# A change to a kernel

A Trainium2 kernel in Tile. Each change is traced through the code before it is run; then its result is given, and at the end why.

## The inputs

From the reference program:

~~~python
D_MODEL = 1024
BATCH = 1
SEQ = 1024
DEPTH = 1
CHUNK = 64
N_META = 16
Q_BLOCK = 128
N_PAD = Q_BLOCK - N_META
PREFIX = N_PAD + N_META
MIX_WIDTH = D_MODEL
RET_HEADS = 4
RET_DV = (MIX_WIDTH // 2) // RET_HEADS
RET_DK = RET_DV // 2
FOX_HEADS = 8
FOX_DH = (MIX_WIDTH // 2) // FOX_HEADS
D_FF = 2816
CONV_W = 3
ROPE_BASE = 10000.0
EPS = 1e-6
NEG = -1e30
RET_QK = RET_HEADS * RET_DK
RET_V = RET_HEADS * RET_DV
FOX_W = FOX_HEADS * FOX_DH
SPLIT_POINTS = (RET_QK, 2 * RET_QK, 2 * RET_QK + RET_V, 2 * RET_QK + 2 * RET_V,
                2 * RET_QK + 2 * RET_V + FOX_W, 2 * RET_QK + 2 * RET_V + 2 * FOX_W,
                2 * RET_QK + 2 * RET_V + 3 * FOX_W)
IN_WIDTH = 2 * RET_QK + 2 * RET_V + 3 * FOX_W + FOX_HEADS
kernel_name = "hymba_retention_fox_convffn_block"
_drawn_inputs = setup_inputs
def setup_inputs(seed: int = 0) -> dict:
    key = jax.random.key(seed)
    ks = jax.random.split(key, 13)
    f32 = jnp.float32
    return {
        "x": jax.random.normal(ks[0], (BATCH, SEQ, D_MODEL), f32),
        "meta_tokens": jax.random.normal(ks[1], (N_META, D_MODEL), f32),
        "attn_norm_g": 1.0 + 0.02 * jax.random.normal(ks[2], (DEPTH, D_MODEL), f32),
        "w_in": jax.random.normal(ks[3], (DEPTH, D_MODEL, IN_WIDTH), f32) * D_MODEL ** -0.5,
        "fox_forget_b": jax.random.uniform(ks[4], (DEPTH, FOX_HEADS), f32, 1.0, 5.0),
        "ret_norm_g": 1.0 + 0.02 * jax.random.normal(ks[5], (DEPTH, RET_V), f32),
        "w_out": jax.random.normal(ks[6], (DEPTH, MIX_WIDTH, D_MODEL), f32) * MIX_WIDTH ** -0.5,
        "ffn_norm_g": 1.0 + 0.02 * jax.random.normal(ks[7], (DEPTH, D_MODEL), f32),
        "w_up": jax.random.normal(ks[8], (DEPTH, D_MODEL, 2 * D_FF), f32) * D_MODEL ** -0.5,
        "conv_w": jax.random.normal(ks[9], (DEPTH, CONV_W, D_FF), f32) * CONV_W ** -0.5,
        "conv_b": 0.02 * jax.random.normal(ks[10], (DEPTH, D_FF), f32),
        "w_down": jax.random.normal(ks[11], (DEPTH, D_FF, D_MODEL), f32) * D_FF ** -0.5,
        "final_norm_g": 1.0 + 0.02 * jax.random.normal(ks[12], (D_MODEL,), f32),
    }
def setup_inputs(seed=0):
    import zlib
    import numpy as np
    out = dict(_drawn_inputs(seed))
    spreads = {}
    factors = {'attn_norm_g': 2.919,
     'ret_norm_g': 6.514,
     'ffn_norm_g': 4.136,
     'conv_b': 6.086,
     'final_norm_g': 2.891}
    for name, (base, spread) in spreads.items():
        noise = np.random.default_rng([zlib.crc32(name.encode()), seed]).standard_normal(out[name].shape)
        drawn = base * np.exp(spread * noise) if base else spread * noise
        out[name] = __import__('jax').numpy.asarray(drawn.astype(out[name].dtype))
    for name, factor in factors.items():
        out[name] = (out[name] * factor).astype(out[name].dtype)
    return out
~~~

## The kernel

This version passes the check below. Parts that the changes do not touch are left out, as marked.

~~~python
from contextlib import ExitStack, nullcontext
import numpy as np
import concourse.bass as bass
import concourse.tile as tile
from concourse import mybir
from concourse.bass import bass_isa
from concourse._compat import with_exitstack
F32 = mybir.dt.float32
F32R = mybir.dt.float32r
AF = mybir.ActivationFunctionType
ALU = mybir.AluOpType
PSUM = bass.MemoryType.PSUM
DRAM = bass.MemoryType.DRAM
P = 128
NM = 16
NF = 1024
NT = NM + NF
Q0 = 14
NQ = NT - Q0
KT = 8
NH_R = 4
NH_F = 8
NFT = 22
EPS = 1e-6
NEG = -1e30
CH_Q = [(0, 342), (342, 342), (684, 342)]
CX_T = [(0, 272), (272, 256), (528, 256), (784, 256)]
CX_Q = [(0, 258), (258, 256), (514, 256), (770, 256)]
TT = [(0, NM)] + [(NM + P * j, P) for j in range(8)]
KTILES = [(P * j, min(P, NT - P * j)) for j in range(9)]
S_AG, S_FG, S_LG, S_RG = 0, 8, 16, 24
S_CW, S_CB, S_FB, S_END = 28, 94, 116, 124
FX = {}
# ... lines 34 to 41 left out
RVW = [520, 512]
CHUNKS = [(14, 242), (256, 256), (512, 256), (768, 272)]
CW = 272
XG = [0, NM + 256, NM+512, NM+768, NT]
XT = [0, 3, 5, 7, 9]
RVE = "dve"
GL = [0, 0, 1, 1]
W1 = [1, 1, 1, 1, 1, 1, 1, 1]
XB = 4
RV = 3
LW = [[max(0, q + n - max(q, P * j)) for j in range(9) if P * j < q + n] for q, n in CHUNKS]
GRP = 2
NATIVE = (2, 3)
NA = 6
NB_ = 0
RB = 2
AHEAD = 1
ND = CHUNKS[3][0] - Q0
GP = 3
WARM = 9
WAB = 2
W0P = 3
NM_ = 2
SCALE = [[], [], [0, 1], [4, 5]]
SC6 = 1
SCP = 0
FIN = 1
FCH = [(0, 512), (512, 256), (768, 256)]
@with_exitstack
def tile_hymba_block(ctx, tc, xt, xn, wrv0, wrv1, wft, wout, wup, wdn, small, cst, rope, dtab, out):
    nc = tc.nc
    act, dve, pool, pe, sp = nc.scalar, nc.vector, nc.gpsimd, nc.tensor, nc.sync
    def f(t):
        return t.bitcast(F32)
    def mk(es, name, bufs=1, **kw):
        return es.enter_context(tc.tile_pool(name=name, bufs=bufs, reuse_waits="tile", **kw))
    cp = mk(ctx, "const")
    dr = ctx.enter_context(tc.tile_pool(name="dram", bufs=1, space=DRAM))
    eps_ = ExitStack()
    pj = mk(eps_, "psj", 3, space=PSUM)
    pq = mk(eps_, "psq", 3, space=PSUM)
    pv = mk(eps_, "psv", 2, space=PSUM)
    names = {id(pj): "psj", id(pq): "psq", id(pv): "psv"}
    mix_d = [dr.tile([P, NQ], F32, name=f"mix{k}") for k in range(KT)]
    def bank(pl):
        n = names[id(pl)]
        return pl.tile([P, 512], F32, tag=n, name=n)
    sm = cp.tile([P, S_END], F32, name="sm")
    idf = cp.tile([P, P], F32, name="idf")
    idr = cp.tile([P, P], F32R, name="idr")
    ones = cp.tile([P, 1], F32, name="ones")
    epsc = cp.tile([P, 1], F32, name="epsc")
    msk = cp.tile([P, P], F32R, name="msk")
    c_d = dr.tile([3, 9 * NH_F * P], F32, name="c_d")
    rts = [cp.tile([P, 9], F32, name=f"rts{i}") for i in range(len(XG) - 1)]
    r9 = cp.tile([P, 9], F32, name="r9")
    rT = cp.tile([9, P], F32, name="rT")
    def split(hi, lo, src, eng_lo):
        act.copy(hi, src)
        eng_lo.tensor_tensor(lo, src, f(hi), op=ALU.subtract)
    def rstd(d, n, src, scale, pl):
        pc, fc = (104, 10) if n == NT else (114, 9)
        ps = bank(pl)
        for c in range(fc):
            pe.matmul(ps[:pc, c:c + 1], lhsT=src[:, c::fc], rhs=ones, start=True, stop=True)
        r = cp.tile([P, 10], F32, tag="rst", name="rst", bufs=2)
        act.activation(r[:pc, :fc], ps[:pc, :fc], AF.Sqrt, bias=epsc[:pc], scale=scale)
        dve.reciprocal(r[:pc, :fc], r[:pc, :fc])
        sp.dma_start(d.rearrange("o (p c) -> (o p) c", c=fc), r[:pc, :fc])
# ... lines 111 to 113 left out
    def xbuf(ci, name):
        return xp.tile([P, KT * 272 if ci == 0 else 2 * NQ], F32R, tag="x0" if ci == 0 else "xc", name=name,
                       bufs=2 if ci == 0 else 6)
    xc = [[xbuf(ci, f"x{e}{ci}")[:, :KT * (b - a)].rearrange("p (k n) -> p k n", k=KT) for e in "hl"]
          for ci, (a, b) in enumerate(zip(XG, XG[1:]))]
    def X(e, k, a, n):
        ci = max(i for i in range(4) if XG[i] <= a)
        return xc[ci][e][:, k, a - XG[ci]:a - XG[ci] + n]
    wb = ExitStack()
    wf = mk(wb, "wf", 2)
    rb = wf.tile([P, NT], F32, name="rb", bufs=1)
    wge = ExitStack()
    wg = mk(wge, "wg", 2)
    def stage(nm, dt=F32):
        return sp_.tile([P, NT], dt, tag="st", name=nm)
    def load_ft(name, eng_lo, after=None):
        off = FX[name]
        hs, ls = [], []
        for half in range(2):
            raw = wf.tile([P, 512], F32, tag="raw", name="f_raw", bufs=RB)
            with tc.issue_after(after.ins) if after is not None else nullcontext():
                sp.dma_start(raw, wft[:, off + half * 512:off + (half + 1) * 512])
            h = wg.tile([P, 4, P], F32R, tag="fh", name="f_hi")
            l = wg.tile([P, 4, P], F32R, tag="fl", name="f_lo")
# ... lines 138 to 141 left out
    def proj_t(unit, chunks, t0):
        hs, ls = unit
        pss = []
        for a, n in chunks:
            pss.append(bank(pj)[:, :n])
            for k in range(KT):
                w_h, w_l = hs[k // 4][:, k % 4, :], ls[k // 4][:, k % 4, :]
                for i, (w_, e) in enumerate(((w_h, 0), (w_h, 1), (w_l, 0))):
                    pe.matmul(pss[-1], lhsT=w_, rhs=X(e, k, t0 + a, n),
                              start=(k == 0 and i == 0), stop=(k == KT - 1 and i == 2))
            yield pss[-1], (a, n)
    def proj_n(wt, k, ps, t0, c0, w):
        w_h, w_l = wt[k]
        x_h, x_l = X(0, k, t0, P), X(1, k, t0, P)
        pe.matmul(ps[:, :w], lhsT=x_h, rhs=w_h[:, c0:c0 + w], start=(k == 0), stop=False)
        pe.matmul(ps[:, :w], lhsT=x_h, rhs=w_l[:, c0:c0 + w], start=False, stop=False)
        pe.matmul(ps[:, :w], lhsT=x_l, rhs=w_h[:, c0:c0 + w], start=False, stop=(k == KT - 1))
    def load_rv(p, wr, pool_, k):
        w = RVW[p]
        raw = pool_.tile([P, 520], F32, tag="raw", name="rv_raw", bufs=RV)
        sp.dma_start(raw[:, :w], (wrv0, wrv1)[p][:, k * w:(k + 1) * w])
        h = wr.tile([P, 520], F32R, tag="rh", name="rv_hi", bufs=8)
        l = wr.tile([P, 520], F32R, tag="rl", name="rv_lo", bufs=8)
        split(h[:, :w], l[:, :w], raw[:, :w], (dve if RVE == "dve" or (RVE == "mix" and k % 2) else pool) if p == 0 else (dve, pool)[W1[k]])
        return h, l
    def forget_gates(bb, z):
        n = 9 * NH_F
        zf = z.rearrange("p a b -> p (a b)")
        t1, t2, t3, t4 = [bb.tile([P, n], F32, tag=f"fg{i}", name=f"fg{i}") for i in range(4)]
# ... lines 171 to 183 left out
        tri = bb.tile([P, 2 * P], F32, tag="tri", name="tri")
        sp.dma_start(tri, cst[:, P:3 * P])
        ps = bank(pq)
        pe.matmul(ps[:, :n], lhsT=tri[:, :P], rhs=t2, start=True, stop=True)
        pe.matmul(ps[:, n:2 * n], lhsT=tri[:, P:], rhs=t2, start=True, stop=True)
        cs = bb.tile([P, n], F32, tag="fg3", name="cs")
        cp_ = bb.tile([P, n], F32, tag="fg1", name="cp")
# ... lines 191 to 195 left out
        dve.tensor_tensor(cs[:, NH_F:], cs[:, NH_F:], cp_[:, :n - NH_F], op=ALU.subtract)
        pst = bank(pq)
        ct = bb.tile([P, 2 * P], F32, tag="tri", name="ct")
        for i in range(3):
            c_ = bb.tile([P, n], F32R, tag="fg0", name="cpc")
# ... lines 201 to 207 left out
    def head_sum(h, rs_, sq, c_):
        pool.partition_all_reduce(rs_, sq, P, bass_isa.ReduceOp.add)
        sp.dma_start(ro_d[h][:, c_], rs_[0:1, :])
    def head_rstd(h):
        r = cp.tile([P, 10], F32, tag="rst", name="rst", bufs=2)
        ro2 = ro_d[h].rearrange("o (p c) -> (o p) c", c=9)
        sp.dma_start(r[:114, :9], ro2)
        act.activation(r[:114, :9], r[:114, :9], AF.Sqrt, bias=epsc[:114], scale=1.0 / P)
        dve.reciprocal(r[:114, :9], r[:114, :9])
        sp.dma_start(ro2, r[:114, :9])
    def retention(p, wt, ps_first):
        rw = RVW[p] - 256
        ots = [gp.tile([P, NQ], F32, tag="g", name="ot") for _ in range(2)]
        dts = []
        for s in range(2):
            dt = bk.tile([P, 514], F32, tag="dt", name="dt", bufs=2)
            sp.dma_start(dt, dtab[2 * p + s])
            dts.append(dt)
        rss = [bb.tile([P, P], F32, tag="rs", name="rs", bufs=2) for _ in range(2)]
        r2s = [None, None]
        if p == 0:
            z = bk.tile([P, 9, NH_F], F32, tag="z", name="z")
            pool.memset(z, 200.0)
        ev = [0]
        for b in range(4):
# ... lines 233 to 239 left out
            for j in js:
                t0, r = TT[j]
                tb = bk.tile([P, 384], F32, tag="ropet", name="ropet", bufs=3)
                sp.dma_start(tb[:r], rope[p, :r, j * 384:(j + 1) * 384])
                if ps_first is not None and b == 0:
                    ps = ps_first[0][j]
                else:
                    ps = bank(pj)
                    for k in range(KT):
                        proj_n(wt, k, ps, t0, 0, rw)
                y = bk.tile([P, 4, 2, 32], F32, tag="ry", name="ry", bufs=2)
# ... lines 251 to 256 left out
                t1 = bk.tile([P, 4, 2, 32], F32, tag="rt1", name="rt1", bufs=2)
                t2 = bk.tile([P, 4, 2, 32], F32, tag="rt2", name="rt2", bufs=2)
# ... lines 259 to 263 left out
                nq = bk.tile([P, 384], F32R, tag="nq", name="nq", bufs=4)
                nk = bk.tile([P, 4, 64], F32R, tag="nk", name="nk", bufs=5)
# ... lines 266 to 273 left out
            for nm in ("ka", "qa", "ql", "kb", "qb"):
                if nm != "ql":
                    ops[nm] = bk.tile([P, CW], F32R, tag=nm, name=nm, bufs=2)
                def src(j, r):
                    nkf = nks[j].rearrange("p a b -> p (a b)")
                    return {"ka": nkf[:r, 0:P], "kb": nkf[:r, P:256], "qa": nqs[j][:r, 0:P],
                            "qb": nqs[j][:r, P:256], "ql": nqs[j][:r, 256:384]}[nm]
                ps = bank(pq)
                for j in js:
                    t0, r = TT[j]
# ... lines 284 to 292 left out
            for j in js:
                t0, r = TT[j]
                if ps_first is not None and b == 0:
                    ps = ps_first[1][j]
                else:
                    ps = bank(pj)
                    for k in range(KT):
                        proj_n(wt, k, ps, t0, rw, 256)
                vn = bk.tile([P, 2, 2, P], F32R, tag="vn", name="vn", bufs=5)
# ... lines 302 to 307 left out
            for s in range(2):
# ... lines 309 to 313 left out
                for (j, q_) in keys:
                    t0, r = TT[j]
                    n = g1 - q_
                    ps = bank(pq)
                    kc = slice(t0 - g0, t0 - g0 + P)
                    pe.matmul(ps[:, :n], lhsT=k2[:, kc], rhs=q2[:, q_ - g0:q_ - g0 + n], start=True, stop=False)
                    pe.matmul(ps[:, :n], lhsT=k2[:, kc], rhs=ql[:, q_ - g0:q_ - g0 + n], start=False, stop=True)
                    sf = bb.tile([P, 258], F32, tag="sf", name="sf", bufs=2)
                    sh = bb.tile([P, 258], F32R, tag="sh", name="sh", bufs=3)
                    sl = bb.tile([P, 258], F32R, tag="sl", name="sl", bufs=3)
# ... lines 324 to 327 left out
                    sls.append(sl)
                po = bank(pv)
                first = True
                if b > 0:
# ... lines 332 to 344 left out
                if b < 3:
                    pu = bank(pv)
                    for i, j in enumerate(js):
                        r = TT[j][1]
# ... lines 349 to 351 left out
                    R = rss[s]
                    tmp = bb.tile([P, P], F32, tag="rtmp", name="rtmp", bufs=1)
# ... lines 354 to 361 left out
                    r2 = bb.tile([P, P], F32R, tag=f"r2{s}", name="r2", bufs=2)
                    act.copy(r2[hs_], R[hs_])
                    dve.tensor_tensor(r2[ls_], R[hs_], f(r2)[hs_], op=ALU.subtract)
                    r2s[s] = r2
            if p == 0 and b == NB_:
                norms()
        def fin():
            for s in range(2):
                h = 2 * p + s
                sq = bb.tile([P, NQ], F32, tag="rsq", name="rsq") if p == 0 else stage("rsq")[:, :NQ]
# ... lines 372 to 375 left out
                else:
                    for hf in range(2):
                        c_ = slice(hf * NQ // 2, (hf + 1) * NQ // 2)
                        rs_ = bb.tile([P, NQ // 2], F32, tag="rss", name="rss")
# ... lines 380 to 389 left out
    qz = [[bk.tile([P, CW], F32R, name=f"qz{i}{s}") for s in range(2)] for i in range(2)]
# ... lines 391 to 393 left out
    warm = cp.tile([P, 1], F32, name="warm")
# ... lines 395 to 397 left out
    XW = max(b - a for a, b in zip(XG, XG[1:]))
    lx = []
    wt0 = []
    zt = xsp.tile([P, 640], F32R, name="zt")
    pool.memset(f(zt), 0.0)
    for _ in range(WARM):
        pe.matmul(bank(pv), lhsT=zt[:, 0:P], rhs=zt[:, P:], start=True, stop=True)
    pool.memset(r9, 0.0)
    for q_ in qz:
        pool.memset(f(q_[0])[64:P], 0.0)
        pool.memset(f(q_[1])[0:64], 0.0)
    for r_ in rts:
        pool.memset(r_, 1.0)
    ps_first = ([bank(pj) for _ in range(3)], [bank(pq) for _ in range(3)])
    def load_x(k, gi):
        c0, c1 = XG[gi], XG[gi + 1]
        n = c1 - c0
        xs = xsp.tile([P, XW], F32, tag="xs", name="xs", bufs=XB)[:, :n]
        lx.append(sp.dma_start(xs, xt[:, k * NT + c0:k * NT + c1]))
        if gi == 0:
            wt0.append(load_rv(0, wr, xsp, k))
        g = sm[:, S_AG + k:S_AG + k + 1]
        act.activation(xc[gi][0][:, k, :], xs, AF.Copy, scale=g)
        dve.scalar_tensor_tensor(xc[gi][1][:, k, :], xs, g, f(xc[gi][0])[:, k, :], op0=ALU.mult, op1=ALU.subtract)
    def rt_cols(gi):
        tiles = TT[XT[gi]:XT[gi + 1]]
        n = len(tiles)
        r_ = rts[gi][:, XT[gi]:XT[gi] + n]
        for i, (t0, r) in enumerate(tiles):
            xr = xsp.tile([P, 1024], F32, tag="xr", name="xr", bufs=2)
            lx.append(sp.dma_start(xr[:r], xn[t0:t0 + r, :]))
            act.activation(xr[:r], xr[:r], AF.Square, accum_out=r_[:r, i:i + 1])
        act.activation(r_, r_, AF.Sqrt, bias=epsc, scale=1.0 / 1024)
        dve.reciprocal(r_, r_)
# ... lines 432 to 450 left out
    ro_d = [dr.tile([1, NQ], F32, name=f"ro{h}") for h in range(4)]
    def norms():
        for i, r in enumerate(rts):
            dve.tensor_copy(r9[:, XT[i]:XT[i + 1]], r[:, XT[i]:XT[i + 1]])
        rb_d = dr.tile([1, NT], F32, name="rb_d")
        ps = bank(pv)
        pe.transpose(ps[:9, :P], r9, idf)
        act.copy(rT, ps[:9, :P])
        sp.dma_start(rb_d[:, 0:NM], rT[0:1, 0:NM])
        sp.dma_start(rb_d[:, NM:].rearrange("o (j p) -> (o j) p", p=P), rT[1:9, :])
        sp.dma_start(rb, rb_d.to_broadcast([P, NT]))
# ... lines 462 to 464 left out
    mixg_d = [dr.tile([P, NQ], F32, name=f"mixg{h}") for h in range(7)]
    def gate(h, gt, o, late=False):
        for ps, (a, n) in proj_t(load_ft(f"rg{h}", (dve, pool)[GL[h]], lx[-1] if h == 0 else None), CX_Q, Q0):
            dve.tensor_tensor(gt[:, a:a + n], ps, rb[:, Q0 + a:Q0 + a + n], op=ALU.mult)
        act.activation(gt, gt, AF.Silu)
        if late:
            sp.dma_start(o, ro_d[h].to_broadcast([P, NQ]))
            dve.tensor_tensor(gt, gt, o, op=ALU.mult)
            sp.dma_start(o, mix_d[h])
        dve.scalar_tensor_tensor(gt, gt, sm[:, S_RG + h:S_RG + h + 1], o, op0=ALU.mult, op1=ALU.mult)
        sp.dma_start(mixg_d[h] if late else mix_d[h], gt)
    def scale_rows(k):
        raw, rc = stage("sraw")[:, :NQ], stage("src")[:, :NQ]
        sp.dma_start(raw, mix_d[k])
        sp.dma_start(rc, ro_d[k].to_broadcast([P, NQ]))
        pool.tensor_tensor(raw, raw, rc, op=ALU.mult)
        sp.dma_start(mixg_d[k], raw)
    EARLY = 6
    units_w = ["fq0", "fk0", "fv0", "fq1", "fk1", "fv1", "rg2", "fq2", "fk2", "fv2", "rg3", "fq3", "fk3", "fv3"] + [f"wo{d}" for d in range(KT)]
    raws, wts, qst, kst = {}, {}, {}, {}
    def w_dma(u):
        if u < len(units_w):
            nm = units_w[u]
            src = wout[int(nm[2])] if nm[:2] == "wo" else wft[:, FX[nm]:FX[nm] + KT * P]
            raws[u] = []
            for hf in range(2):
                n = (NA - 4) * P if nm[:2] == "wo" and int(nm[2]) < EARLY and hf else 512
                raw = wf.tile([P, 512], F32, tag="raw", name="f_raw", bufs=RB)
                sp.dma_start(raw[:, :n], src[:, hf * 512:hf * 512 + n])
                raws[u].append((raw, n // P))
# ... lines 495 to 507 left out
    pS = mk(ef, "psS", 3, space=PSUM)
    pO, pj = (mk(ef, n, 2, space=PSUM) for n in ("psO", "psD"))
    pT = mk(ef, "psT", 1, space=PSUM)
    names.update({id(pS): "psS", id(pT): "psT", id(pO): "psO", id(pj): "psD"})
    fa = ExitStack()
    fp = mk(fa, "fp", 1, side="right")
# ... lines 514 to 516 left out
    HS = (slice(0, 64), slice(64, P))
    m7 = []
    k1, kB, q1, qB, qm = [[fp.tile([P, NT], F32R, name=f"{n}{s}") for s in range(2)]
# ... lines 520 to 527 left out
    vaH = [(fq, fp)[i].tile([P, 9, 3, 64], F32R, name=f"vaH{i}") for i in range(2)]
    vaL = [(fq, fp)[i].tile([P, 9, 3, 64], F32R, name=f"vaL{i}") for i in range(2)]
# ... lines 530 to 532 left out
    mxs = [fp.tile([P, 9, 3], F32, name=f"mx{i}") for i in range(2)]
    for t in mxs:
        pool.memset(t, NEG)
    rs_d = [dr.tile([1, NQ], F32, name=f"rs{i}") for i in range(2)]
    md = [dr.tile([2, 9 * P], F32, name=f"md{i}") for i in range(2)]
    def w_split(u):
        if u < len(units_w):
            wts[u] = []
            for raw, n in raws.pop(u):
                h = wg.tile([P, 4, P], F32R, tag="fh", name="f_hi")
                l = wg.tile([P, 4, P], F32R, tag="fl", name="f_lo")
                split(h[:, :n], l[:, :n], raw.rearrange("p (a b) -> p a b", b=P)[:, :n], dve)
                wts[u].append((h, l))
    def v_tiles(vst, p, g0, g1):
        T = bank(pT)
        for j in range(g0, g1):
            r = KTILES[j][1]
            pe.transpose(T[:r, (j - g0) * P:(j - g0 + 1) * P], vst[:, P * j:P * j + r], idf)
        for a, b, r in ((g0, min(g1, 8), P), (8, g1, NT - 8 * P)):
            if a < b:
                src = T[:r, (a - g0) * P:(b - g0) * P].rearrange("p (j s e) -> p j s e", s=2, e=64)
                hi, lo = vaH[p % 2][:r, a:b, 0::2, :], vaL[p % 2][:r, a:b, 0::2, :]
                act.copy(hi, src)
                dve.tensor_tensor(lo, src, f(hi), op=ALU.subtract)
    def gate_tail(h, gt):
        o = stage("aux")[:, :NQ]
        act.activation(gt, gt, AF.Silu)
        sp.dma_start(o, ro_d[h].to_broadcast([P, NQ]))
        def step1():
            dve.tensor_tensor(gt, gt, o, op=ALU.mult)
            sp.dma_start(o, mix_d[h])
        def step2():
            dve.scalar_tensor_tensor(gt, gt, sm[:, S_RG + h:S_RG + h + 1], o, op0=ALU.mult, op1=ALU.mult)
            sp.dma_start(mixg_d[h], gt)
        return [lambda: None, step1, lambda: None, step2]
    VT = ((0, 2), (2, 4), (4, 6), (6, 9))
    mt = {}
    def dense():
        late, c = [], 0
        def add(*x):
            nonlocal c
            if not late:
                c = 0
            late.extend(x)
        def tick():
            nonlocal c
            c += 1
            if late and c >= late[0][0]:
                late.pop(0)[1]()
                c = 0
        for u, nm in enumerate(units_w):
# ... lines 584 to 589 left out
            if kind in ("fq", "fk"):
                st = fq.tile([P, NT], F32, tag=kind, name=kind)
# ... lines 592 to 595 left out
            for ci, (a, n) in enumerate(chunks):
                ps = bank(pj)
                for k in range(KT):
                    w_h, w_l = (t[:, k % 4, :] for t in wts[u][k // 4])
                    for i, (w_, e) in enumerate(((w_h, 0), (w_h, 1), (w_l, 0))):
                        pe.matmul(ps[:, :n], lhsT=w_, rhs=X(e, k, t0 + a, n),
                                  start=(k == 0 and i == 0), stop=(k == KT - 1 and i == 2))
                        yield 120
                        tick()
# ... lines 605 to 622 left out
        for _, g in late:
# ... lines 624 to 628 left out
    def prep_k(h):
        p, s = divmod(h, 2)
        h_, o_ = HS[s], HS[1 - s]
        prep_c(h)
        act.copy(kB[s][h_], kst[p][h_])
        dve.tensor_tensor(k1[s][o_], kst[p][h_], f(kB[s])[h_], op=ALU.subtract)
        dup[0] = sp.dma_start(f(k1[s])[h_], f(kB[s])[h_])
    def prep_c(h):
        s = h % 2
        o = 64 - 64 * s
        cd = c_d.rearrange("i (j h p) -> i j h p", h=NH_F, p=P)
        sp.dma_start(f(kB[s])[o:o + 3, 0:NM], cd[:, 0, h, 0:NM])
        sp.dma_start(f(kB[s])[o:o + 3, NM:].rearrange("i (j p) -> i j p", p=P), cd[:, 1:9, h, :])
    def prep_q(h):
        p, s = divmod(h, 2)
        h_, o_ = HS[s], HS[1 - s]
        c = slice(Q0, NT)
        act.copy(q1[s][h_, c], qst[p][h_, c])
        sp.dma_start(f(qm[s])[h_, c], f(q1[s])[h_, c])
        dve.tensor_tensor(qB[s][h_, c], qst[p][h_, c], f(q1[s])[h_, c], op=ALU.subtract)
        dup[0] = sp.dma_start(f(q1[s])[o_, c], f(q1[s])[h_, c])
    def max_step(h, j):
# ... lines 651 to 654 left out
        for ci, a in enumerate(range(0, w, 512)):
            n = min(512, w - a)
            last = a + n == w
            ps = bank(pS)
            pe.matmul(ps[:R - q_, :n], lhsT=qm[s][:, t0 + q_:t0 + R], rhs=kB[s][:, a:a + n], start=True, stop=not last)
            if last:
                pe.matmul(ps[:R - q_, n - R:n], lhsT=msk[:, q_:R], rhs=idr[:, :R], start=False, stop=True)
            dve.tensor_reduce(mxs[s][:R - q_, j, ci:ci + 1], ps[:R - q_, :n], axis=mybir.AxisListType.X, op=ALU.max)
    def max_end(h):
        s = h % 2
        mf = fp.tile([P, 9], F32, tag="mf", name="mf", bufs=2)
        dve.tensor_reduce(mf, mxs[s], axis=mybir.AxisListType.X, op=ALU.max)
        m2 = fp.tile([P, 2, 9], F32R, tag="m2", name="m2", bufs=2)
        dve.tensor_scalar(m2[:, 0, :], mf, -1.0, None, op0=ALU.mult)
        dve.scalar_tensor_tensor(m2[:, 1, :], mf, -1.0, f(m2)[:, 0, :], op0=ALU.mult, op1=ALU.subtract)
        return m2
    def max_rows(h, m2):
        s = h % 2
        T = bank(pT)
        pe.transpose(T[:18, :P], f(m2).rearrange("p a b -> p (a b)"), idf)
        mr = fp.tile([18, P], F32, tag="mr", name="mr", bufs=1)
        act.copy(mr, T[:18, :P])
        sp.dma_start(md[s].rearrange("i (j p) -> (i j) p", p=P), mr)
        o = 64 - 64 * s + 3
        sp.dma_start(f(qB[s])[o:o + 2, Q0:P], md[s][:, 0:P - Q0])
        dup[0] = sp.dma_start(f(qB[s])[o:o + 2, P:NT], md[s][:, P:NT])
    def head_units(h):
        us = []
        for ci, (qs, qn) in enumerate(CHUNKS):
# ... lines 684 to 697 left out
    NU = len(units) // NH_F
    pt, po_ = {}, {}
    def part_s(t):
        h, ci, parts = units[t]
        s = h % 2
        ps = bank(pS)
        pf = fp.tile([P, 512], F32, tag="pf", name="pf", bufs=3)
        P2 = fp.tile([P, 2, 512], F32R, tag="P2", name="P2", bufs=4)
        spans = []
        for (i, q0, n, off) in parts:
            t0, r = KTILES[i]
            diag = q0 < t0 + r
            for e, (k_, q_) in enumerate(((k1, q1), (kB, qB))):
                pe.matmul(ps[:r, off:off + n], lhsT=k_[s][:, t0:t0 + r], rhs=q_[s][:, q0:q0 + n],
                          start=(e == 0), stop=(e == 1 and not diag))
            if diag:
                m = t0 + r - q0
                pe.matmul(ps[:r, off:off + m], lhsT=idr[:, :r], rhs=msk[:, q0 - t0:r], start=False, stop=True)
            if spans and spans[-1][0] == r:
                spans[-1][2] = off + n
            else:
# ... lines 719 to 724 left out
    def part_d(t):
        P2, pf, spans = pt[t]
        for r, a, b in spans:
            dve.tensor_tensor(P2[:r, 1, a:b], pf[:r, a:b], f(P2)[:r, 0, a:b], op=ALU.subtract)
    o_t = {}
    def part_v(t):
        h, ci, parts = units[t]
# ... lines 732 to 734 left out
        last_u = t + 1 == len(units) or units[t + 1][:2] != (h, ci)
        if (h, ci) not in po_:
            po_[h, ci] = bank(pO)
        po = po_[h, ci]
        for x, (i, q0, n, off) in enumerate(parts):
            r = KTILES[i][1]
            vH = vaH[p % 2][:r, i, s:s + 2, :].rearrange("p a b -> p (a b)")
            vL = vaL[p % 2][:r, i, s:s + 2, :].rearrange("p a b -> p (a b)")
            fin = last_u and x == len(parts) - 1
            for e, (v_, P_) in enumerate(((vH, 0), (vH, 1), (vL, 0))):
                pe.matmul(po[:, q0 - qs:qn], lhsT=v_, rhs=P2[:r, P_, off:off + n],
                          start=(i == 0 and e == 0), stop=(fin and e == 2))
        if not last_u:
            return
        h_, o_ = HS[s], HS[1 - s]
        if h not in o_t:
            o_t[h] = fp.tile([P, NQ], F32, tag="o", name="o", bufs=2)
# ... lines 752 to 760 left out
        if ci == 3:
            row = 64 - 64 * s
            sp.dma_start(rs_d[s], o[row:row + 1, :])
            sr = fp.tile([P, 9], F32, tag="sr", name="sr", bufs=2)
            sp.dma_start(sr[:114], rs_d[s].rearrange("o (p c) -> (o p) c", c=9))
            o_t[h] = (o, sr)
    def norm1(h):
        s = h % 2
        o, sr = o_t[h]
        dve.reciprocal(sr[:114], sr[:114])
        sp.dma_start(rs_d[s].rearrange("o (p c) -> (o p) c", c=9), sr[:114])
        rc = stage("rc")[:, :NQ] if wA[0] is None else wA[0].tile([P, NQ], F32, tag="rc", name="rc", bufs=1)
        sp.dma_start(rc[HS[s]], rs_d[s].to_broadcast([64, NQ]))
        o_t[h] = (o, rc)
    def norm2(h):
        p, s = divmod(h, 2)
        h_ = HS[s]
        o, rc = o_t.pop(h)
        dve.tensor_tensor(o[h_], o[h_], rc[h_], op=ALU.mult)
        if p < 3:
            sp.dma_start(mixg_d[4 + p][h_, :], o[h_])
        else:
            act.copy(m7[0][h_], o[h_])
            dve.tensor_tensor(m7[1][h_], o[h_], f(m7[0])[h_], op=ALU.subtract)
    def load_m(k, m):
        raw = f(m)[:, 1, :]
        with tc.issue_after(dup[0].ins):
            sp.dma_start(raw, mixg_d[k])
    def split_m(k):
        m = mt[k]
        split(m[:, 0, :], m[:, 1, :], f(m)[:, 1, :], dve)
    hres = [dr.tile([P, NQ], F32, name=f"hres{d}") for d in range(EARLY)]
    hst = {}
    def h_load(d):
        if d < EARLY:
            hst[d] = stage("hst")[:, :NQ] if wA[0] is None else wA[0].tile([P, NQ], F32, tag="hst", name="hst", bufs=3)
            sp.dma_start(hst[d], xt[:, d * NT + Q0:(d + 1) * NT])
    def fill(u0):
        pss = {}
        def part(d, ci, ks, first, stop):
            if first:
                pss[ci] = bank(pj)
            ps, (a, n) = pss[ci], CH_Q[ci]
            for k in ks:
                w_h, w_l = (t[:, k % 4, :] for t in wts[u0 + d][k // 4])
                for i, (w_, hl) in enumerate(((w_h, 0), (w_h, 1), (w_l, 0))):
                    pe.matmul(ps[:, :n], lhsT=w_, rhs=mt[k][:, hl, a:a + n],
                              start=(first and k == ks[0] and i == 0), stop=(stop and k == ks[-1] and i == 2))
                    yield 160
            if stop:
                dve.tensor_tensor(hst[d][:, a:a + n], ps[:, :n], hst[d][:, a:a + n], op=ALU.add)
# ... lines 812 to 834 left out
    ENG = {mybir.EngineType.PE, mybir.EngineType.DVE, mybir.EngineType.Activation, mybir.EngineType.Pool}
    LAG = 3
# ... lines 837 to 839 left out
    def run(upto):
        while done[0] < upto:
            c = next(dn, 0)
            if c == 0:
                done[0] = 1 << 60
            done[0] += c
    U = KT * 9 * 160
    V = U
    F = EARLY * 9 * NA * 160
    END = 11 * U + 3 * U + F + 2400
    g0 = 3 * U + U // 2
    GOAL = [g0 + (END - g0) * h // 8 for h in range(8)] + [1 << 50]
# ... lines 852 to 855 left out
    SPLIT = (4, 4, 5, 5, 6, 7, 8, 8, 9)
    with tc.manual_schedule(engines=ENG):
        for s_ in range(2):
            rs_ = fp.tile([P, NQ], F32, tag="o", name="rss", bufs=2)
# ... lines 860 to 877 left out
        for t in range(len(units) + LAG):
            h, at = divmod(t, NU)
            if h < 7:
                want = GOAL[h] + (GOAL[h + 1] - GOAL[h]) * (at + 1) // NU
            else:
                want = GOAL[7] + (END - GOAL[7]) * (t - 7 * NU + 1) // (NU + LAG)
            run((done[0] + want) // 2)
            if h == 6 and at == 4:
                fqs.close()
                wA[0] = mk(fqs, "wA", side="right")
            if h == 6 and at == 4:
                m7 += [mt[7][:, 0, :], mt[7][:, 1, :]]
            if h == 6 and at == 12:
                load_m(6, mt[6])
            if h == 7 and at == 4:
                split_m(6)
            if t < len(units):
                part_s(t)
            if 0 <= t - 1 < len(units):
                part_d(t - 1)
            if 0 < h and at == 6:
                norm1(h - 1)
            if 0 < h and at == 10:
                norm2(h - 1)
            if t < len(units):
                if h < 7:
                    if at == 0 and h > 0:
                        prep_q(h + 1)
                    if at == 1 and h > 0:
                        prep_k(h + 1)
                    for j in range(9):
                        if SPLIT[j] == at:
                            max_step(h + 1, j)
                    if at == SPLIT[8]:
                        m2 = max_end(h + 1)
                    if at == SPLIT[8] + 1:
                        max_rows(h + 1, m2)
            run(want)
            if t - LAG >= 0:
                part_v(t - LAG)
        run(1 << 50)
    fqs.close()
    fa.close()
    ef.close()
    pj = mk(ctx, "psj", 3, space=PSUM)
    pq = mk(ctx, "psq", 3, space=PSUM)
    pv = mk(ctx, "psv", 2, space=PSUM)
    names.update({id(pj): "psj", id(pq): "psq", id(pv): "psv"})
    hr_ = mk(ctx, "hr", side="right")
    H = [hr_.tile([P, NQ], F32, name=f"H{d}") for d in range(KT)]
    fh = ExitStack()
    hp = mk(fh, "hp", side="right")
    hss = [hp.tile([P, 2, NQ], F32R, name=f"hs{d}") for d in range(KT)]
    wo = mk(fh, "wo", side="right")
    acc2 = stage("acc2")[:, :NQ]
    ORD = (6, 7, 0, 1, 2, 3, 4, 5)
    CK = (KT - NA) * P
    def load_w(d):
        raw = wo.tile([P, CK], F32, tag="eraw", name="wo_raw", bufs=2)
        sp.dma_start(raw, wout[d][:, NA * P:])
        wh = wo.tile([P, CK], F32R, tag="eh", name="wo_h", bufs=2)
        wl = wo.tile([P, CK], F32R, tag="el", name="wo_l", bufs=2)
        split(wh, wl, raw, pool)
        return wh, wl
    def rest_mm(di, d, w):
        pss = [bank(pj if di % 2 == 0 else pq) for _ in CH_Q]
        k0 = NA if d < EARLY else 0
        for k in range(k0, KT):
            if d < EARLY:
                w_h, w_l = (w_[:, (k - NA) * P:(k - NA + 1) * P] for w_ in w)
            else:
                w_h, w_l = (w_[:, k % 4, :] for w_ in w[k // 4])
            for i, (w_, hl) in enumerate(((w_h, 0), (w_h, 1), (w_l, 0))):
                for ps, (a, n) in zip(pss, CH_Q):
                    pe.matmul(ps[:, :n], lhsT=w_, rhs=mt[k][:, hl, a:a + n],
                              start=(k == k0 and i == 0), stop=(k == KT - 1 and i == 2))
        return pss
    def rest_h(d, pss):
        for ps, (a, n) in zip(pss, CH_Q):
            dve.tensor_tensor(H[d][:, a:a + n], ps[:, :n], H[d][:, a:a + n], op=ALU.add)
        act.activation(hss[d][:, 0, :], H[d], AF.Copy, scale=sm[:, S_FG + d:S_FG + d + 1])
    def rest_l(d):
        dve.scalar_tensor_tensor(hss[d][:, 1, :], H[d], sm[:, S_FG + d:S_FG + d + 1], f(hss[d])[:, 0, :],
                                 op0=ALU.mult, op1=ALU.subtract)
    def rest_s(d):
        if d == ORD[0]:
            act.activation(acc2, H[d], AF.Square)
        else:
            sq = stage("sq3")[:, :NQ]
            act.activation(sq, H[d], AF.Square)
            (pool if d in (0, 2) else dve).tensor_tensor(acc2, acc2, sq, op=ALU.add)
    def up_w(ft):
        hs, ls = [], []
        for half in range(2):
            raw = wu.tile([P, 1024], F32, tag="raw", name="u_raw", bufs=2)
            h = wu.tile([P, 4, 2, P], F32R, tag="uh", name="u_hi")
            l = wu.tile([P, 4, 2, P], F32R, tag="ul", name="u_lo")
            sp.dma_start(raw, wup[ft, :, half * 1024:(half + 1) * 1024])
            split(h.rearrange("p a b c -> p (a b c)"), l.rearrange("p a b c -> p (a b c)"), raw, pool)
            hs.append(h)
            ls.append(l)
            if ft == 0:
                yield
        yield hs, ls
    def up_mm(w, ab, pss, chunks, t0):
        hs, ls = w
        for ki, k in enumerate(ORD):
            wh_, wl_ = hs[k // 4][:, k % 4, ab, :], ls[k // 4][:, k % 4, ab, :]
            for i, (w_, hl) in enumerate(((wh_, 0), (wh_, 1), (wl_, 0))):
                for ps, (a, n) in zip(pss, chunks):
                    pe.matmul(ps[:, :n], lhsT=w_, rhs=hss[k][:, hl, t0 + a:t0 + a + n],
                              start=(ki == 0 and i == 0), stop=(ki == KT - 1 and i == 2))
    rb2d = dr.tile([1, NQ], F32, name="rb2_d")
    ew = []
    with tc.manual_schedule(engines=ENG):
        for d in ORD:
            sp.dma_start(H[d], hres[d] if d < EARLY else xt[:, d * NT + Q0:(d + 1) * NT])
        for di, d in enumerate(ORD):
            if di in (0, 1):
                ew.append(load_w(di))
                w = wts[units_w.index(f"wo{d}")]
            else:
                w = ew.pop(0)
            pss = rest_mm(di, d, w)
            if 1 < di and di < EARLY:
                ew.append(load_w(di))
            rest_h(d, pss)
            if di:
                rest_l(ORD[di - 1])
                rest_s(ORD[di - 1])
            if di == 1:
                wb.close()
                wu = mk(fh, "wu", 2, side="right")
                w0 = up_w(0)
            if di in (4, 5):
                next(w0)
        rest_l(ORD[-1])
        pa0 = [bank(pj) for _ in CH_Q]
        w0 = next(w0)
        up_mm(w0, 0, pa0, CH_Q, 0)
        rest_s(ORD[-1])
        rstd(rb2d, NQ, acc2, 1.0 / 1024, pv)
    wa.close()
    fw = mk(ctx, "fw")
    rb2 = fw.tile([P, NQ], F32, name="rb2")
    sp.dma_start(rb2, rb2d.to_broadcast([P, NQ]))
    def up(ft):
        if ft == 0:
            w, pa = w0, pa0
        else:
            w = next(up_w(ft))
            pa = [bank(pj) for _ in CH_Q]
            up_mm(w, 0, pa, CH_Q, 0)
        at = fw.tile([P, NQ], F32, tag="at", name="at")
        for ps, (a, n) in zip(pa, CH_Q):
            dve.tensor_tensor(at[:, a:a + n], ps[:, :n], rb2[:, a:a + n], op=ALU.mult)
        cw = [sm[:, S_CW + 22 * i + ft:S_CW + 22 * i + ft + 1] for i in range(3)]
        ca = fw.tile([P, NF], F32, tag="ca", name="ca")
        act.activation(ca, at[:, 0:NF], AF.Copy, scale=cw[0])
        dve.scalar_tensor_tensor(ca, at[:, 1:1 + NF], cw[1], ca, op0=ALU.mult, op1=ALU.add)
        dve.scalar_tensor_tensor(ca, at[:, 2:2 + NF], cw[2], ca, op0=ALU.mult, op1=ALU.add)
        act.activation(ca, ca, AF.Silu, bias=sm[:, S_CB + ft:S_CB + ft + 1])
        chb = [(0, 512), (512, 512)]
        pb = [bank(pv) for _ in chb]
        up_mm(w, 1, pb, chb, 2)
        bt = fw.tile([P, NF], F32, tag="bt", name="bt")
        for ps, (a, n) in zip(pb, chb):
            dve.tensor_tensor(bt[:, a:a + n], ps[:, :n], rb2[:, 2 + a:2 + a + n], op=ALU.mult)
        dve.tensor_tensor(bt, bt, ca, op=ALU.mult)
        u = fw.tile([P, 2, NF], F32R, tag="u", name="u", bufs=2)
        act.copy(u[:, 0, :], bt)
        dve.tensor_tensor(u[:, 1, :], bt, f(u)[:, 0, :], op=ALU.subtract)
        wraw = fw.tile([P, 1024], F32, tag="draw", name="d_raw")
        sp.dma_start(wraw, wdn[ft])
        wh = fw.tile([P, 1024], F32R, tag="dh", name="d_hi", bufs=2)
        wl = fw.tile([P, 1024], F32R, tag="dl", name="d_lo", bufs=2)
        split(wh, wl, wraw, pool)
        return u, wh, wl
    def down_mm(ps, st, n, c0, d, first, stop):
        u, wh, wl = st
        w_h, w_l = wh[:, d * P:(d + 1) * P], wl[:, d * P:(d + 1) * P]
        pe.matmul(ps[:, :n], lhsT=w_h, rhs=u[:, 0, c0:c0 + n], start=first, stop=False)
        pe.matmul(ps[:, :n], lhsT=w_h, rhs=u[:, 1, c0:c0 + n], start=False, stop=False)
        pe.matmul(ps[:, :n], lhsT=w_l, rhs=u[:, 0, c0:c0 + n], start=False, stop=stop)
    def down_h(ps, c0, n, d):
        hsl = H[d][:, 2 + c0:2 + c0 + n]
        dve.tensor_tensor(hsl, hsl, ps[:, :n], op=ALU.add)
    def down(st, c0, n, d):
        ps = bank(pq)
        down_mm(ps, st, n, c0, d, True, True)
        down_h(ps, c0, n, d)
    prev = []
    for ft in range(NFT):
        prev.append(up(ft))
        if 0 < ft < NFT - 1:
            for d in range(KT):
                for c0 in (0, 512):
                    down(prev[0], c0, 512, d)
            prev.pop(0)
    fh.close()
    es = mk(ctx, "es", 2, side="right")
    on = es.tile([P, P], F32, name="on", bufs=1)
    pool.memset(on, 1.0)
    acs, prs, prb, fos, fr = {}, {}, {}, {}, {}
    def square(ci, d):
        c0, n = FCH[ci]
        hsl = H[d][:, 2 + c0:2 + c0 + n]
        if d == 0:
            acs[ci] = es.tile([P, 512], F32, tag="ac", name="ac3")[:, :n]
            act.activation(acs[ci], hsl, AF.Square)
        else:
            sq = es.tile([P, 512], F32, tag="sq4", name="sq4", bufs=4)[:, :n]
            act.activation(sq, hsl, AF.Square)
            pool.tensor_tensor(acs[ci], acs[ci], sq, op=ALU.add)
    def sums(ci):
        m = FCH[ci][1] // P
        ps = bank(pj)
        for j in range(m):
            pe.matmul(ps[:, j:j + 1], lhsT=acs[ci][:, j * P:(j + 1) * P], rhs=ones, start=True, stop=True)
        fr[ci] = es.tile([P, 4], F32, tag="fr", name="fr", bufs=3)[:, :m]
        act.activation(fr[ci], ps[:, :m], AF.Sqrt, bias=epsc, scale=1.0 / 1024)
    def spread(ci):
        dve.reciprocal(fr[ci], fr[ci])
        n = FCH[ci][1]
        prs[ci] = bank(pv)[:, :n]
        dgs = []
        for j in range(n // P):
            dgs.append(es.tile([P, P], F32, tag="dg", name="dg", bufs=4))
            act.activation(dgs[-1], idf, AF.Copy, scale=fr[ci][:, j:j + 1])
        return dgs
    def spread_mm(ci, dgs):
        for j, dg in enumerate(dgs):
            pe.matmul(prs[ci][:, j * P:(j + 1) * P], lhsT=on, rhs=dg, start=True, stop=True)
    def fo_tile(ci, d):
        n = FCH[ci][1]
        m = 512 // n
        if (ci, d // m) not in fos:
            fos[ci, d // m] = es.tile([P, m, n], F32, tag=f"fo{n}", name="fo", bufs=8)
        return fos[ci, d // m][:, d % m, :]
    def fo_store(ci, d):
        c0, n = FCH[ci]
        m = 512 // n
        if d % m == m - 1:
            sp.dma_start(out[(d + 1 - m) * P:(d + 1) * P, c0:c0 + n].rearrange("(a p) n -> p a n", p=P), fos[ci, d // m])
    def fo_dve(ci, d):
        c0, n = FCH[ci]
        dve.scalar_tensor_tensor(fo_tile(ci, d), H[d][:, 2 + c0:2 + c0 + n], sm[:, S_LG + d:S_LG + d + 1], prs[ci],
                                 op0=ALU.mult, op1=ALU.mult)
        fo_store(ci, d)
    def fo_act(ci, d):
        c0, n = FCH[ci]
        if ci not in prb:
            prb[ci] = es.tile([P, 512], F32, tag="prs", name="prs")[:, :n]
            act.copy(prb[ci], prs[ci])
        act.activation(fo_tile(ci, d), H[d][:, 2 + c0:2 + c0 + n], AF.Copy, scale=sm[:, S_LG + d:S_LG + d + 1])
    def fo_pool(ci, d):
        ot = fo_tile(ci, d)
        pool.tensor_tensor(ot, ot, prb[ci], op=ALU.mult)
        fo_store(ci, d)
    with tc.manual_schedule(engines=ENG):
        dgs = {}
        for ci, (c0, n) in enumerate(FCH):
            lead = 3 if ci == 0 else 0
            pss = [bank(pq) for _ in range(lead)]
            for d in range(lead):
                down_mm(pss[d], prev[0], n, c0, d, True, False)
            for d in range(KT):
                if d < lead:
                    ps = pss[d]
                else:
                    ps = bank(pq)
                    down_mm(ps, prev[0], n, c0, d, True, False)
                down_mm(ps, prev[1], n, c0, d, False, True)
                if ci and d == (3, 1)[ci - 1]:
                    sums(ci - 1)
                if ci and d == (5, 3)[ci - 1]:
                    spread_mm(ci - 1, dgs[ci - 1])
                down_h(ps, c0, n, d)
                square(ci, d)
                if ci and d == (3, 1)[ci - 1]:
                    dgs[ci - 1] = spread(ci - 1)
                if (ci, d) in ((1, 6), (1, 7), (2, 1), (2, 3), (2, 5)):
                    fo_dve(0, {(1, 6): 0, (1, 7): 1, (2, 1): 2, (2, 3): 3, (2, 5): 4}[ci, d])
        fo_act(1, 4)
        fo_act(1, 5)
        sums(2)
        for d in (5, 6, 7):
            fo_dve(0, d)
        fo_dve(1, 0)
        dgs[2] = spread(2)
        spread_mm(2, dgs[2])
        fo_act(1, 6)
        fo_act(1, 7)
        for d in (4, 5, 6, 7):
            fo_pool(1, d)
        for d in range(1, 4):
            fo_dve(1, d)
        for d in range(4, 8):
            fo_act(2, d)
        for d in range(4):
            fo_dve(2, d)
        for d in range(4, 8):
            fo_pool(2, d)
def _tables():
    f64 = np.float64
    inv = (np.float32(1.0) / (np.float32(10000.0) ** (np.arange(32, dtype=np.float32) / np.float32(32)))).astype(np.float32)
    t = np.arange(NT)
    ang = ((t + 112).astype(np.float32)[:, None] * inv[None, :]).astype(np.float32).astype(f64)
    cos, sin = np.cos(ang), np.sin(ang)
    blk0 = np.where(t < NM, NM, NM + 256 * ((t - NM) // 256))
    gam = 1.0 - 2.0 ** (-5.0 - np.arange(NH_R))
    rope = np.zeros((2, P, 9, 384), np.float32)
    for p in range(2):
        ws = [gam[2 * p + s] ** (t - blk0) for s in range(2)]
        ws += [gam[2 * p + s] ** (blk0 + 256 - t) * 0.125 for s in range(2)]
        cw = np.stack([w[:, None] * cos for w in ws], 1)
        sw = np.stack([np.stack([-w[:, None] * sin, w[:, None] * sin], 1) for w in ws], 1)
        row = np.concatenate([cw.reshape(NT, 128), sw.reshape(NT, 256)], 1)
        for j, (t0, r) in enumerate(TT):
            rope[p, :r, j] = row[t0:t0 + r]
    dtab = np.zeros((NH_R, P, 514), np.float32)
    n = np.arange(P)
    for h in range(NH_R):
        g = gam[h]
        gi = g ** -256.0
        k, q = n[:, None], n[None, :]
        same = (k // 64) == (q // 64)
        dtab[h, :, 0:128] = gi * np.where(q >= k, 1.0, np.where(same, g ** (2.0 * np.maximum(k - q, 0)), 0.0))
        dtab[h, :, 128:256] = gi
        k, q = np.arange(NM)[:, None], np.arange(Q0, Q0 + 258)[None, :]
        dtab[h, :NM, 256:514] = gi * np.where(q >= k, 1.0, g ** (2.0 * np.maximum(k - q, 0)))
    cst = np.zeros((P, 3 * P), np.float32)
    cst[:, 0:P] = np.eye(P)
    cst[:, P:2 * P] = n[:, None] <= n[None, :]
    cst[:, 2 * P:] = 1.0
    return cst, rope.reshape(2, P, 9 * 384), dtab
def _pack(inputs):
    a = {k: np.asarray(v) for k, v in inputs.items()}
    tr = lambda w: w.reshape(-1, P, w.shape[1]).transpose(1, 0, 2)
    xt = tr(np.concatenate([a["meta_tokens"], a["x"][0]], 0).T)
    W = a["w_in"][0]
    c = lambda s, n: list(range(s, s + n))
    pk = lambda cols: tr(W[:, cols]).reshape(P, -1)
    rv = [pk(c(128 * p, 128) + c(256 + 128 * p, 128) + (c(3072, 8) if p == 0 else []) + c(512 + 256 * p, 256))
          for p in range(2)]
    base = {"rg": 1024, "fq": 1536, "fk": 2048, "fv": 2560}
    wft = np.concatenate([pk(c(base[n[:2]] + 128 * int(n[2]), 128)) for n in FX], 1)
    wo = a["w_out"][0].reshape(8, P, 8, P).transpose(2, 1, 0, 3).reshape(8, P, 1024)
    wu = a["w_up"][0].reshape(8, P, 2, NFT, P).transpose(3, 1, 0, 2, 4).reshape(NFT, P, 2048)
    wd = a["w_down"][0].reshape(NFT, P, 1024)
    v = lambda x: x.reshape(-1, P).T
    sm = np.concatenate([v(a["attn_norm_g"][0]), v(a["ffn_norm_g"][0]), v(a["final_norm_g"]), v(a["ret_norm_g"][0])]
                        + [v(a["conv_w"][0][i]) for i in range(3)]
                        + [v(a["conv_b"][0]), np.broadcast_to(a["fox_forget_b"][0], (P, 8))], 1)
    cst, rope, dtab = _tables()
    ar = {"xt": xt.reshape(P, -1), "xn": np.concatenate([a["meta_tokens"], a["x"][0]], 0), "wrv0": rv[0], "wrv1": rv[1], "wft": wft, "wout": wo, "wup": wu, "wdn": wd, "small": sm,
          "cst": cst, "rope": rope, "dtab": dtab}
    return {k: np.ascontiguousarray(x) for k, x in ar.items()}
def kernel(**inputs):
    import concourse.bacc as _bacc
    from concourse.bass_utils import run_bass_kernel_spmd as _run
    nc = _bacc.Bacc("TRN2", target_bir_lowering=False, num_devices=1)
    arrays = _pack(inputs)
    args = [nc.dram_tensor(n, v.shape, mybir.dt.from_np(v.dtype), kind="ExternalInput").ap() for n, v in arrays.items()]
    o = nc.dram_tensor("out_0_dram", (NF, NF), F32, kind="ExternalOutput").ap()
    with tile.TileContext(nc, schedule_with_timeline_sim=True) as tc:
        tile_hymba_block(tc, *args, o)
    r = _run(nc, [arrays], core_ids=[0])
    got = r.results[0]["out_0_dram"]
    return np.ascontiguousarray(got.T).reshape(1, NF, NF)
~~~

## The check

Each version is built for the chip and then run in the instruction-level simulator with its race detector on. The run must end, and the outputs must be finite and agree with the reference within bounds. A version can fail by a data race, a semaphore race, a deadlock, NaN or inf, wrong values, a read of memory that it has not written, or a refusal by the build. The simulator fills memory that was never written with NaN and refuses most reads of bytes that still belong to an earlier tile. Tile gives a tile its slot at its first write; tiles of one tag take their slots in the order in which the code first writes them, while other ready work may be reordered; a deadlock over slots is found when the kernel is built.

## Change 1, to the kernel above

~~~diff
--- before.py
+++ after.py
@@ -1137,8 +1137,8 @@
     with tc.manual_schedule(engines=ENG):
         dgs = {}
         for ci, (c0, n) in enumerate(FCH):
-            lead = 3 if ci == 0 else 0
-            pss = [bank(pq) for _ in range(lead)]
+            lead = 6 if ci == 0 else 0
+            pss = [bank(pq if i < 3 else pj) for i in range(lead)]
             for d in range(lead):
                 down_mm(pss[d], prev[0], n, c0, d, True, False)
             for d in range(KT):
@@ -1148,35 +1148,34 @@
                     ps = bank(pq)
                     down_mm(ps, prev[0], n, c0, d, True, False)
                 down_mm(ps, prev[1], n, c0, d, False, True)
-                if ci and d == (3, 1)[ci - 1]:
+                if ci and d == (4, 2)[ci - 1]:
                     sums(ci - 1)
-                if ci and d == (5, 3)[ci - 1]:
+                if ci and d == (6, 4)[ci - 1]:
                     spread_mm(ci - 1, dgs[ci - 1])
                 down_h(ps, c0, n, d)
                 square(ci, d)
-                if ci and d == (3, 1)[ci - 1]:
+                if ci and d == (4, 2)[ci - 1]:
                     dgs[ci - 1] = spread(ci - 1)
-                if (ci, d) in ((1, 6), (1, 7), (2, 1), (2, 3), (2, 5)):
-                    fo_dve(0, {(1, 6): 0, (1, 7): 1, (2, 1): 2, (2, 3): 3, (2, 5): 4}[ci, d])
-        fo_act(1, 4)
+                if (ci, d) in ((1, 7), (2, 0), (2, 2), (2, 4), (2, 6)):
+                    fo_dve(0, {(1, 7): 0, (2, 0): 1, (2, 2): 2, (2, 4): 3, (2, 6): 4}[ci, d])
         fo_act(1, 5)
+        fo_act(1, 6)
         sums(2)
         for d in (5, 6, 7):
             fo_dve(0, d)
         fo_dve(1, 0)
         dgs[2] = spread(2)
         spread_mm(2, dgs[2])
-        fo_act(1, 6)
         fo_act(1, 7)
-        for d in (4, 5, 6, 7):
+        for d in (5, 6, 7):
             fo_pool(1, d)
-        for d in range(1, 4):
+        for d in range(1, 5):
             fo_dve(1, d)
-        for d in range(4, 8):
+        for d in range(5, 8):
             fo_act(2, d)
-        for d in range(4):
+        for d in range(5):
             fo_dve(2, d)
-        for d in range(4, 8):
+        for d in range(5, 8):
             fo_pool(2, d)
 def _tables():
     f64 = np.float64
~~~

### Trace

1. The diff, hunk by hunk.
 - `lead = 6 if ci == 0`, with `bank(pq if i < 3 else pj)`: the first chunk opens six accumulation groups, three in tag psq and three in tag psj.
 - `sums` and `spread` move to `d == (4, 2)[ci - 1]`, and `spread_mm` moves to `(6, 4)`. These touch psj, psv, `fr` and `dg`.
 - The in-loop `fo_dve(0, ...)` calls move to (1,7), (2,0), (2,2), (2,4), (2,6).
 - After the loop, ScalarE now takes d = 5, 6, 7 for chunk 1 and VectorE takes d = 1..4. The pool loop becomes `(5, 6, 7)`.
 - Chunk 2: ScalarE and pool take 5..7, VectorE takes 0..4.

2. Does the six-deep lead fit PSUM? psq has 3 slots, psj 3, psv 2: eight banks. The lead fills psq 0..2 with d = 0..2 and psj 0..2 with d = 3..5. psj was last used by `pa` in `up`, whose readers `dve.tensor_tensor(at[...], ps...)` are emitted earlier. At ci = 0, d = 6 `bank(pq)` needs the slot of `pss[0]`, whose reader `down_h` was emitted at d = 0. At d = 7 it needs the slot of `pss[1]`, read at d = 1. No cycle arises.

3. Do open groups clear each other's written-bits? The Trainium skill's PSUM page says a first matmul clears bits over its whole 2 KiB bank. Each of the six groups has a bank of its own (512 fp32 = 2 KiB), and `down_mm(ps, prev[1], n, c0, d, False, True)` continues in the same bank, so all six partial sums survive.

4. Is psj free for `sums(0)`? It is called at (1,4). The psj readers are `down_h` for d = 3, 4, 5 of chunk 0, all emitted earlier on VectorE. `sums(1)` at (2,2) and `sums(2)` take the next slots. The `acs` sources are complete: square(0,7) precedes (1,4), and square(1,7) precedes (2,2). Tag `ac` has the pool default of 2 slots; `acs[2]` is first written at (2,0), and `acs[0]` was last read by `sums(0)` at (1,4). This closes.

5. Are `dgs` and `prs` made before use? At (1,4) `sums(0)` writes `fr[0]`, then `spread(0)` builds four `dg` tiles and allocates `prs[0]`. At (1,6) `spread_mm(0, dgs[0])` fills it. The first `fo_dve(0, 0)` is at (1,7), after it. For chunk 1: spread at (2,2), matmul at (2,4). `dg` has 4 slots; those of chunk 0 were released by the matmuls at (1,6). `prs[2]` is the third psv tile and needs the bank of `prs[0]`, whose last readers are `fo_dve(0, 5..7)`, emitted before `spread(2)` and `spread_mm(2, dgs[2])`. This closes.

6. Are all chunk 0 outputs produced once? In-loop: (1,7)→0, (2,0)→1, (2,2)→2, (2,4)→3, (2,6)→4; after the loop 5, 6, 7. With n = 512, m = 1, so every d stores its own tile. Tag `fo512` has 8 slots for 8 tiles. Complete.

7. Chunks 1 and 2 have n = 256 and `m = 512 // n` = 2, so a tile holds a pair of d values: (0,1), (2,3), (4,5), (6,7). The store fires only at `if d % m == m - 1`, that is at odd d, and sends the whole `fos[ci, d // m]` for both halves. The question is whether both halves are written when the odd d calls it.

8. Chunk 2, in code order: `fo_act(2, 5..7)`, then `fo_dve(2, 0..4)`, then `fo_pool(2, 5..7)`. Pair (4,5): half 1 is written by ScalarE at 5, half 0 by VectorE at 4, and the store comes at pool 5. Both are written. Pairs (0,1) and (2,3) are stored by VectorE at 1 and 3; pair (6,7) by pool at 7. Good.

9. Chunk 1, in code order: `fo_act(1, 5)`, `fo_act(1, 6)`, ..., `fo_dve(1, 0)`, ..., `fo_act(1, 7)`, then `for d in (5, 6, 7): fo_pool(1, d)`, then `for d in range(1, 5): fo_dve(1, d)`. The pair (4,5) is tile `fos[1, 2]`. It is created by `fo_act(1, 5)`, which writes only `[:, 1, :]`. `fo_pool(1, 5)` multiplies that half in place and calls `fo_store(1, 5)`: 5 % 2 = 1, so the DMA reads `fos[1, 2]`, halves 0 and 1.

10. Who has written half 0, `fos[1, 2][:, 0, :]`, by then? Before the change `fo_act(1, 4)` and `fo_pool(1, 4)` did. Now only `fo_dve(1, 4)` writes it, the last trip of `range(1, 5)`, traced after the store. Could the tracker place that write first? In traced order the DMA reads and the later VectorE write is a write after a read, so the write is made to wait for the DMA. The store therefore reads 256 fp32 per partition that this tile never received.

11. Could old contents make it harmless? `fo256` has 8 slots and 8 tiles are used (four per chunk), so no slot holds a previous fo tile. The pool `es` is opened after `fh.close()`, so the bytes are either untouched or left from an earlier pool's tile; neither is valid data. Nor does a later store mend it: `fo_dve(1, 4)` calls `fo_store(1, 4)` with 4 % 2 = 0, which does nothing. Rows 512..639, columns 512..767 of `out` never receive their values.

12. Remaining pairs of chunk 1: (0,1) is written by `fo_dve(1, 0)` and `fo_dve(1, 1)`, stored at 1; (2,3) is stored at 3; (6,7) has both halves from ScalarE, pool 6, then pool 7 stores. `prb[1]` is copied from `prs[1]` at `fo_act(1, 5)`, before pool 5 reads it. Pool operands are all SBUF, as the GpSimd rule against PSUM demands.

13. Weighing: one fault, certain on every schedule, since the store precedes the only write of half 0 in traced order. The forecast is a read by the output DMA of tile bytes not yet written, met at the store of `fos[1, 2]`. NaN or wrong values in the output would be the downstream form of the same fault.

Verdict before the run: it reads memory that it has not written, or goes out of bounds (chance of passing: 3 in 100).

### Result

The version read memory that it had not written, or went out of bounds.

~~~text
RuntimeError: Attempt to read data for sbuf tensor fo_13413 (id: 1270) accessed memory that's potentially conflicting with
  - hs6_7576 (line 930, id: 915)
~~~

## Trying a fix

Steps 9 to 11 found it: fo_13413 is the unwritten half 0 of fos[1, 2], read by the store in fo_pool(1, 5); hs6_7576 is the closed pool's tile whose bytes remain there. A repair must trace fo_dve(1, 4) before that store.

~~~diff
--- before.py
+++ after.py
@@ -1168,8 +1168,8 @@
         spread_mm(2, dgs[2])
         fo_act(1, 7)
+        for d in range(1, 5):
+            fo_dve(1, d)
         for d in (5, 6, 7):
             fo_pool(1, d)
-        for d in range(1, 5):
-            fo_dve(1, d)
         for d in range(5, 8):
             fo_act(2, d)
~~~

With the loops swapped, VectorE's write of half 0 at d = 4 is traced before pool d = 5 stores the pair, so the DMA waits for both halves. VectorE and GpSimd each keep their own order, and chunk 2 already has this shape. No tile, slot or bank is added; prs[1] and prb[1] exist before either loop. What remains is a second fault in the six-bank lead that this one hid, which looks unlikely. Chance of passing: 94 in 100.

The patched version passed the check.

The pass confirms that half 0 of the (4, 5) pair lacked a writer traced before the output DMA; the patched version was not run on a chip. The name `fo_13413` stands for a whole `fo` tile and not for one half: that the tile is `fos[1, 2]` and the half is half 0 comes from the code order, and the pass bears it out. The swap cures this and keeps the change's engine split; the pair's store now waits for VectorE, as it needs to. "A repair must trace" is too strong: storing each half separately would also do. `if d % m == m - 1` in `fo_store` still rests on the odd d coming last.

## Why change 1 failed

The check's own rule decides: the simulator refuses most reads of bytes that still belong to an earlier tile, this store's included, and a tracker orders a DMA only after writes traced before it. In the earlier kernel `fo_act(1, 4)` and the pool loop `(4, 5, 6, 7)` filled half 0 before the store. A chip would be harmed (not run): the stale bytes go out and no later store replaces them.

The trace in hindsight. The forecast was right. Step 9 decided it, by writing the post-loop calls of chunk 1 in code order; step 10 identified the missing writer and step 11 showed that no later store mends it. The message settles step 11's choice between untouched bytes and bytes of an earlier pool: they were an earlier tile's. The patched version leaves the six-group lead and the moved `sums` and `spread` calls unchanged, so its pass bears out steps 2 to 5 for the simulator. No second fault showed.

To carry over. When work on parts of a shared output tile moves between engines or loops, list the calls in code order and check that every part is written before the call that triggers the store. A trigger tied to the highest index holds only while that index comes last.
